# A change to a kernel

A Trainium2 kernel in raw Bass. Each change is traced through the code before it is run; then its result is given, and at the end why.

## The inputs

From the reference program:

~~~python
D_MODEL = 1024
BATCH = 1
SEQ = 512
DEPTH = 2
DEC_BATCH = 1
DEC_SEQ = 64
PAST_LEN = 128
CHUNK = 64
Q_BLOCK = 128
DSA_Q_BLOCK = 32
NORM_EPS = 1e-6
SUBLN_EPS = 1e-5
N_EVEN = (DEPTH + 1) // 2
N_ODD = DEPTH // 2
MLA_HEADS = 8
MLA_NOPE = 128
MLA_ROPE = 64
MLA_V = 128
Q_LORA = 384
KV_LORA = 256
ROPE_THETA = 10000.0
MLA_SCALE = (MLA_NOPE + MLA_ROPE) ** -0.5
DIFF_HEADS = 8
DIFF_DIM = 64
DIFF_SCALE = DIFF_DIM ** -0.5
DIFF_QK = DIFF_HEADS * 2 * DIFF_DIM
DSA_HEADS = 8
DSA_DIM = 128
DSA_W = DSA_HEADS * DSA_DIM
DSA_SCALE = DSA_DIM ** -0.5
IDX_HEADS = 8
IDX_DIM = 64
IDX_SCALE = IDX_DIM ** -0.5 * IDX_HEADS ** -0.5
DSA_TOPK = 256
NUM_BUCKETS = 32
MAX_DISTANCE = 128
REL_HEADS = 8
D_FF = -(-8 * D_MODEL // (3 * 256)) * 256
IN_EVEN = Q_LORA + KV_LORA + MLA_ROPE + 3 * DIFF_QK
SPLIT_EVEN = [Q_LORA, Q_LORA + KV_LORA, Q_LORA + KV_LORA + MLA_ROPE,
              Q_LORA + KV_LORA + MLA_ROPE + DIFF_QK, Q_LORA + KV_LORA + MLA_ROPE + 2 * DIFF_QK]
~~~

The reference program's inputs, by name, type and shape:

~~~text
x_prompt: float32 [1, 512, 1024]
x_sample: float32 [1, 64, 1024]
cache_mla_ckv: float32 [1, 1, 128, 256]
cache_mla_kpe: float32 [1, 1, 128, 64]
cache_diff_k: float32 [1, 1, 128, 8, 128]
cache_diff_v: float32 [1, 1, 128, 8, 128]
cache_dsa_k: float32 [1, 1, 128, 8, 128]
cache_dsa_v: float32 [1, 1, 128, 8, 128]
cache_dsa_kidx: float32 [1, 1, 128, 64]
g_attn_even: float32 [1, 1024]
w_in_even: float32 [1, 1024, 3776]
g_q_lora: float32 [1, 384]
w_q_up: float32 [1, 384, 1536]
g_kv_lora: float32 [1, 256]
w_kv_up: float32 [1, 256, 2048]
lambda_q1: float32 [1, 64]
lambda_k1: float32 [1, 64]
lambda_q2: float32 [1, 64]
lambda_k2: float32 [1, 64]
g_diff_subln: float32 [1, 128]
w_out_even: float32 [1, 2048, 1024]
g_attn_odd: float32 [1, 1024]
w_in_odd: float32 [1, 1024, 3656]
w_out_odd: float32 [1, 1024, 1024]
rel_bias_table: float32 [32, 8]
g_ffn: float32 [2, 1024]
w_gate: float32 [2, 1024, 2816]
w_up: float32 [2, 1024, 2816]
w_down: float32 [2, 2816, 1024]
g_final: float32 [1024]
~~~

## The kernel

This version passes the check below. Parts that the changes do not touch are left out, as marked.

~~~python
import math
from contextlib import ExitStack
import numpy as np
import concourse.bass as bass
from concourse import mybir
F32 = mybir.dt.float32
F32R = mybir.dt.float32r
BF16 = mybir.dt.bfloat16
ALU = mybir.AluOpType
ACT = mybir.ActivationFunctionType
P = 128
D = 1024
DT = D // P
SEQ, DEC, PAST = 512, 64, 128
CHUNK = 64
NT = SEQ + DEC
HALF = NT // 2
NK = NT + PAST
KHALF = NK // 2
QT = SEQ // P
TOK_TILES = QT + 1
NORM_EPS, SUBLN_EPS = 1e-6, 1e-5
HEADS = 8
HD = 128
Q_LORA, KV_LORA, ROPE = 384, 256, 64
QLT, KLT = Q_LORA // P, KV_LORA // P
# ... lines 27 to 39 left out
EVEN_LAT = Q_LORA + KV_LORA + ROPE
ODD_IDX = 3 * HEADS * HD
UNIT = 8 * P
SLOTS_ATTENTION, SLOTS_FFN = 3, 4
AHEAD = 2
BIG = -1.0e30
TAKEN = -3.0e38
BIAS_W = SEQ + DEC + PAST
# ... lines 48 to 52 left out
    def add(self, *name):
        self.index[name] = len(self.names)
        self.names.append(name)
    def at(self, *name):
        return self.index[name]
    def made(self, *name):
        return self.index[name] + 1
def kind_of(h):
    return ("mla", "diff", "dsa")[h // HEADS]
LAYER_HEADS = (range(0, 16), range(16, 24))
# ... lines 63 to 71 stand in the diff
}
SLOTS = 8
def chunks(g):
    if kind_of(g) == "mla":
        total = {"q": QLT, "k": KLT, "v": KLT, "pe": QLT, "ps": QLT}
        return [None if c[0] in ("pe", "ps") and g % 2 else (*c, total[c[0]]) for c in CHUNKS["mla"]]
    return [(*c, DT) for c in CHUNKS["full"]]
# ... lines 79 to 101 stand in the diff
        else:
# ... lines 103 to 109 stand in the diff
            tr.add("kc", g)
            tr.add("k", g)
    def plan_burst(p):
# ... lines 113 to 134 stand in the diff
                tr.add("p", h, s - 2)
            if s == 7 and g is not None and kind_of(g) != "mla":
                tr.add("kc", g)
                tr.add("k", g)
            if c:
# ... lines 140 to 200 stand in the diff
        jobs.add("ckv", i)
    jobs.add("kpe")
    tr.add("cc")
    for t in range(TOK_TILES):
        tr.add("lat", t)
    plan_prologue(0)
    for h in LAYER_HEADS[0]:
# ... lines 208 to 220 stand in the diff
    IDX_TILES = (3, 2, 1, 4)
    for t in IDX_TILES:
        for hh in range(HEADS):
            scores(("i", t, hh), hh % 2)
    plan_prologue(16)
    for h in LAYER_HEADS[1]:
# ... lines 227 to 233 stand in the diff
    unit_dmas = {n: 1 for n in units.names}
    unit_dmas[("kp",)] = 2
    unit_dmas[("ks",)] = 4
    for n in units.names:
# ... lines 238 to 241 left out
    slot_of, before_in_slot, raw_value = {}, {}, {}
    held, run = [None] * SLOTS_FFN, [0] * SLOTS_FFN
    for n in units.names:
        free = range(SLOTS_FFN if n[0] in "gud" else SLOTS_ATTENTION)
        slot = min(free, key=lambda x: -1 if held[x] is None else units.at(*held[x]))
        slot_of[n], before_in_slot[n] = slot, held[slot]
# ... lines 248 to 253 stand in the diff
            turned.add(*n)
    def hidden_made(layer, part):
        return FT * layer + sum(PARTS[:part + 1])
    ctx = ExitStack()
    with ctx:
        base = (nc.sbuf_base + 63) // 64 * 64
        cursor = [base]
        def at(name, shape, dt, offset):
            return nc.alloc_sbuf_tensor_at(name, shape, dt, offset=offset)
# ... lines 263 to 277 left out
        RAW = [sb(f"RAW{i}", [P, UNIT]) for i in range(SLOTS_ATTENTION)]
        WH = [sb(f"WH{i}", [P, UNIT], F32R) for i in range(SLOTS_ATTENTION)]
        WL = [sb(f"WL{i}", [P, UNIT], F32R) for i in range(SLOTS_ATTENTION)]
        own = nc.sbuf_usable_end // 32 * 32 - 3 * size([P, UNIT], F32)
        (raw, wh, wl), e = overlay(own, ("RAW3", [P, UNIT], F32), ("WH3", [P, UNIT], F32R), ("WL3", [P, UNIT], F32R))
# ... lines 283 to 305 left out
        MIXh, MIXl = sb("MIXh", [P, 2, NT], F32R), sb("MIXl", [P, 2, NT], F32R)
# ... lines 307 to 311 left out
        (COS, SIN), end = overlay(second, ("COS", [P, NT], F32), ("SIN", [P, NT], F32))
# ... lines 313 to 321 left out
        (KPEh, KPEl), end = overlay(extras, ("KPEh", [P, NK], F32R), ("KPEl", [P, NK], F32R))
        (MH0, MH1), end2 = overlay(extras, ("MH0", [P, BIAS_W], F32), ("MH1", [P, BIAS_W], F32))
        MH = (MH0, MH1)
        extras2 = max(end, end2)
        (QGh, QGl, CKh, CKl), end = overlay(
            extras2, ("QGh", [P, QLT, NT], F32R), ("QGl", [P, QLT, NT], F32R),
            ("CKh", [P, KLT, NK], F32R), ("CKl", [P, KLT, NK], F32R))
# ... lines 329 to 357 left out
        ACC = [pb("ACC0", 1024), pb("ACC1", 1024)]
# ... lines 359 to 363 left out
        w_hi, w_lo, w_lo_pool, w_used = sem("w_hi"), sem("w_lo"), sem("w_lo_pool"), sem("w_used")
        acc_done, acc_free = sem("acc_done"), sem("acc_free")
        t_done, t_free = sem("t_done"), sem("t_free")
        s_done, s_free = sem("s_done"), sem("s_free")
        job_hi, job_lo = sem("job_hi"), sem("job_lo")
# ... lines 369 to 384 left out
        y_done = sem("y_done")
        lam_dot, lam_exp, lat_ready, lat_root, rb_recip = (
# ... lines 387 to 393 stand in the diff
            return t[:, :].rearrange("p (b c) -> p b c", b=2)[:, :, 0:KHALF]
        def two(t, n=HALF):
# ... lines 396 to 413 left out
        def by_pool(name):
            return len(name) > 1 and name[0] in ("q", "k", "v", "wo") and name[1] >= HEADS
        def lo_made(name):
            upto = units.names[:units.made(*name)]
# ... lines 418 to 423 stand in the diff
        GQ, GKV, GS = 5 * DT, 5 * DT + QLT, 5 * DT + QLT + KLT
        XFIN = DT
        block = ctx.enter_context(nc.Block())
        @block.sync
        def _(sp):
# ... lines 429 to 431 left out
            def unit_loads(name):
# ... lines 433 to 447 left out
                if w in ("q", "k", "v") and kind_of(g) != "mla":
                    src, first = (w_even, EVEN_LAT) if kind_of(g) == "diff" else (w_odd, 0)
# ... lines 450 to 463 left out
            def load_unit(*name):
                raw, loaded = RAW[slot_of[name]], raw_in[slot_of[name]]
                if before_in_slot[name]:
                    sp.wait_ge(*lo_made(before_in_slot[name]))
                if name[0] == "pe":
                    wq = a["w_q_up"][0]
                    half = ROPE // 2
                    for k in range(QLT):
                        rows = wq[k * P:(k + 1) * P, :].rearrange("p (h c) -> p h c", c=HD + ROPE)
                        pe = rows[:, name[1]:name[1] + 2, HD:HD + ROPE]
                        dst = raw[:, k * P:(k + 1) * P].rearrange("p (h c) -> p h c", h=2)
                        dsw = raw[:, (QLT + k) * P:(QLT + k + 1) * P].rearrange("p (h c) -> p h c", h=2)
                        sp.dma_start(dst, pe).then_inc(loaded, 16)
                        sp.dma_start(dsw[:, :, 0:half], pe[:, :, half:ROPE]).then_inc(loaded, 16)
                        sp.dma_start(dsw[:, :, half:ROPE], pe[:, :, 0:half]).then_inc(loaded, 16)
                    return
                for off, n, src in unit_loads(name):
                    sp.dma_start(raw_view(name, off, n), src).then_inc(loaded, 16)
# ... lines 482 to 502 left out
            sp.wait_ge(acc_free, acc.made("vrow"))
            sp.dma_start(scratch["vrow"], VROW[:, :]).then_inc(v_st, 16)
            sp.wait_ge(v_st, 16)
            sp.dma_start(NSK[:, :, :], bass.AP(scratch["vrow"].tensor, 0, [[1, P], [REL, HEADS], [1, SEQ]])).then_inc(v_ld, 16)
            for h in range(HEADS):
                sp.wait_ge(bias_made, h + 1)
                sp.dma_start(scratch["bias"][h], STAGE[h % 2][:, :]).then_inc(bias_st[h % 2], 16)
# ... lines 510 to 512 left out
            sp.wait_ge(acc_free, acc.made("sum", 0))
# ... lines 514 to 516 left out
            def prologue(g):
# ... lines 518 to 520 left out
                else:
                    for w in "qkv":
                        load_unit(w, g)
# ... lines 524 to 544 stand in the diff
                for part, n in enumerate(PARTS):
                    u0 = units.at("g", layer, part, 0)
                    vg = wg.rearrange("(k p) m -> p k m", p=P)
                    vu = wu.rearrange("(k p) m -> p k m", p=P)
                    if part == 0:
                        sp.wait_ge(*lo_made(units.names[u0 - 1]))
# ... lines 551 to 593 left out
        def loop_down(eng, body, layer, part):
            peel = part == len(PARTS) - 1
            with eng.Fori(0, DT // 2 - peel) as i:
                body(i)
            if peel:
# ... lines 599 to 614 stand in the diff
                for m in range(maps(h)):
                    exps.add(h, t, m)
                    exp_before[h, t, m] = last_exp.get(m)
# ... lines 618 to 680 left out
        def split_unit_room(name):
            old = before_in_slot[name]
            if old is None:
                return None
# ... lines 685 to 700 stand in the diff
            def k_tile(out, wh, wl, col, m, xh, xl, first, last, width=HALF):
                lh, ll = wh[:, col:col + m], wl[:, col:col + m]
                for part, (left, right) in enumerate(((lh, xh), (lh, xl), (ll, xh))):
                    for b in range(2):
                        ins = pe.matmul(out[0:m, 512 * b:512 * b + width], left, right[:, b * width:(b + 1) * width],
                                        start=(first and part == 0), stop=(last and part == 2))
                return ins
# ... lines 708 to 712 left out
            def norm_sum(i):
                out = open_pair("sum", i)
                pe.wait_ge(sacc, XFIN * norm_no(i) + XFIN)
                ones_sum(out, SACC).then_inc(acc_done, 1)
            def norm_no(i):
                return i
            def project_x(name, wname, k0, k1, norm, m=P, stride=P):
                out = open_pair(*name) if k0 == 0 else pair(acc.at(*name))
                wh, wl = unit_ready(*wname)
# ... lines 722 to 725 left out
                if k1 == DT:
                    ins.then_inc(acc_done, 1)
# ... lines 728 to 774 left out
            def latent_product(name, wname, first_col, stride, k0, k1, total, xh, xl, width):
                out = open_pair(*name) if k0 == 0 else pair(acc.at(*name))
                wh, wl = unit_ready(*wname)
# ... lines 778 to 811 left out
            def head_scores(h, t):
# ... lines 813 to 820 left out
                for m in range(maps(h)):
# ... lines 822 to 840 left out
                    if kind == "dsa" and t > 0:
                        first, n = sel_cols(t)
# ... lines 843 to 868 left out
            def weighted_values(h):
                out = open_pair("pv", h)
                pe.wait_ge(t_free, tr.made("p", h, QT))
                pe.wait_ge(job_lo, jobs.made("v", h))
# ... lines 873 to 880 left out
                ins.then_inc(acc_done, 1)
            def subnorm_sum(h):
# ... lines 883 to 897 stand in the diff
                    if s < TOK_TILES:
# ... lines 899 to 905 left out
                    if s == 7 and g is not None and kind_of(g) != "mla":
                        keys_to_tokens(g)
# ... lines 908 to 916 stand in the diff
                pe.wait_ge(xg_lo, XFIN * norm + XFIN)
                for part, n in enumerate(PARTS):
                    u0, a0 = units.at("g", layer, part, 0), acc.at("g", layer, part, 0)
                    with pe.Fori(0, n // 2) as i:
                        for j in range(4):
# ... lines 922 to 924 left out
                            wh, wl = WH[slot_at(u0 + j)], WL[slot_at(u0 + j)]
                            for k in range(DT):
                                ins = k_tile(out, wh, wl, k * P, P, XGh[:, k, :], XGl[:, k, :], k == 0, k == DT - 1)
                            ins.then_inc(acc_done, 1)
                    u0, a0, k_half = units.at("d", layer, part, 0, 0), acc.at("d", layer, part, 0), n // 2
                    pe.wait_ge(h_lo, FREE + hidden_made(layer, part))
                    with pe.Fori(0, DT // 2) as i:
                        for j in range(2):
                            out = pair(a0 + j)
                            pe.wait_ge(acc_free, a0 + j - 1 + 2 * i)
                            for half in range(2):
# ... lines 936 to 941 left out
                                ins.then_inc((w_used, acc_done)[half], 1)
            def run_layer_attention(layer):
                for h in LAYER_HEADS[layer]:
                    attention(h)
# ... lines 946 to 952 stand in the diff
                    prepare(g, "pe", 0, QLT)
                    prepare(g, "ps", 0, QLT)
                    prepare(g, "q", 0, QLT)
                    pe.wait_ge(job_lo, jobs.made("ckv", KLT - 1))
# ... lines 957 to 973 left out
            pe.wait_ge(acc_free, acc.made("ki"))
# ... lines 975 to 978 left out
            pe.wait_ge(job_lo, jobs.made("qi", 3))
# ... lines 980 to 1007 left out
                    ins.then_inc(t_done, 1)
# ... lines 1009 to 1016 stand in the diff
                room = split_unit_room(name)
# ... lines 1018 to 1025 stand in the diff
                if name[0] == "v" and kind_of(name[1]) != "mla":
                    act.wait_ge(vc_in, 16 * (name[1] - 7))
                room = job_room(name)
                if room:
                    act.wait_ge(*room)
                act.activation(hi, src, ACT.Copy).then_inc(job_hi, 1)
# ... lines 1032 to 1044 left out
            def root(i):
                act.wait_ge(acc_free, acc.made("sum", i))
# ... lines 1047 to 1049 left out
            act.wait_ge(acc_free, acc.made("gv"))
# ... lines 1051 to 1105 left out
            def turned_hi(h, t):
                out = T[tr.at("p", h, t) % 2]
                act.wait_ge(t_done, tr.made("p", h, t))
                if h:
                    act.wait_ge(acc_done, acc.made("pv", h - 1))
# ... lines 1111 to 1116 left out
            def b_square(h):
                act.wait_ge(acc_free, acc.made("pv", h))
                if h > 8:
                    act.wait_ge(acc_done, acc.made("bs", h - 1))
                act.activation(SQ[:, :], BO[:, h % 2, :], ACT.Square).then_inc(b_sq, 1)
            def b_root(p):
# ... lines 1123 to 1135 stand in the diff
                            store_keys(h)
                    if 2 <= s < 2 + TOK_TILES:
# ... lines 1138 to 1165 stand in the diff
                        begin("wo", h - 1, 1)
                    x_tile(m, norm, GOFF[norm], (acc_free, acc.made("wo", h - 1, m)))
            def ffn(layer):
                norm = 2 * layer + 2
                root(2 * layer + 1)
                for part, n in enumerate(PARTS):
# ... lines 1172 to 1174 left out
                    if part:
                        act.wait_ge(acc_done, acc.made("d", layer, 0, DT - 1))
                    with act.Fori(0, n // 2) as i:
                        for j in range(4):
                            u = u0 + j + AHEAD
                            slot = slot_at(u)
                            act.wait_ge(raw_in[slot], raw_value[units.names[u]] + 16 * i)
                            act.wait_ge(acc_done, a0 + j + 4 * i)
                            act.activation(WH[slot][:, :], RAW[slot][:, :], ACT.Copy).then_inc(w_hi, 1)
# ... lines 1184 to 1191 left out
                    def down(i, is_last=False):
                        for j in range(4):
# ... lines 1194 to 1196 left out
                            else:
                                slot = slot_at(u)
# ... lines 1199 to 1264 left out
        def _(dve):
            steps = [0]
            def link(ins):
                steps[0] += 1
# ... lines 1269 to 1275 stand in the diff
                dve.wait_ge(w_hi, i + 1)
# ... lines 1277 to 1284 stand in the diff
            def times(dst, factor):
                return lambda out: dve.tensor_tensor(two(dst), halves(out), two(factor[:, :]), ALU.mult)
            def add_to_x(m):
                return lambda out: dve.tensor_tensor(two(X[:, m, :]), halves(out), two(X[:, m, :]), ALU.add)
            def x_lo(m, norm):
                gcol = GOFF[norm] + m
                dve.wait_ge(xg_hi, XFIN * norm + m + 1)
                dve.scalar_tensor_tensor(out=XGl[:, m, :], in0=X[:, m, :], scalar=GV[:, gcol:gcol + 1],
                                         in1=XGh[:, m, :].bitcast(F32), op0=ALU.mult, op1=ALU.subtract).then_inc(xg_lo, 1)
            def rstd(i):
                dve.wait_ge(acc_done, acc.made("sum", i))
                dve.tensor_scalar(two(RSTD[:, :]), halves(pair(acc.at("sum", i))), 1.0 / D, NORM_EPS,
                                  ALU.mult, ALU.add).then_inc(acc_free, 1)
# ... lines 1298 to 1302 left out
            dve.wait_ge(acc_done, acc.made("gv"))
            dve.tensor_copy(GV[:, :], pair(acc.at("gv"))[:, 0:NG]).then_inc(acc_free, 1)
            dve.wait_ge(acc_free, acc.made("gv"))
            for m in range(DT):
                dve.wait_ge(acc_done, acc.made("x", m))
                dve.tensor_copy(X[:, m, :], pair(acc.at("x", m))[:, 0:NT]).then_inc(acc_free, 1)
# ... lines 1309 to 1314 left out
            dve.wait_ge(acc_done, acc.made("vrow"))
            dve.tensor_scalar(VROW[:, :], pair(acc.at("vrow"))[0:HEADS, 0:REL], 1.0 / DIFF_SCALE, None, ALU.mult).then_inc(acc_free, 1)
# ... lines 1317 to 1370 left out
                dve.tensor_copy(CKF[0:r, t, :], T[tr.at("lat", t) % 2][0:r, 0:KV_LORA + ROPE]).then_inc(t_free, 1)
# ... lines 1372 to 1428 left out
            def row_maxima(h, t):
# ... lines 1430 to 1434 left out
                for m in range(maps(h)):
# ... lines 1436 to 1444 left out
                    else:
                        bias = MH[h % 2][0:r, SEQ - w:SEQ] if t < QT else MH[h % 2][0:r, SEQ:BIAS_W]
# ... lines 1447 to 1465 left out
            def turned_lo(h, t):
                out = T[tr.at("p", h, t) % 2]
                dve.wait_ge(pt_hi, turned.made("p", h, t))
                if t < QT:
                    dve.tensor_tensor(PTl[:, 0:t + 1, t * P:(t + 1) * P], out[:, 0:(t + 1) * P].rearrange("p (j q) -> p j q", q=P),
                                      PTh[:, 0:t + 1, t * P:(t + 1) * P].bitcast(F32), ALU.subtract).then_inc(t_free, 1)
                else:
                    dve.tensor_tensor(PSl[0:DEC, 0, :], out[0:DEC, 0:DEC], PSh[0:DEC, 0, :].bitcast(F32), ALU.subtract)
# ... lines 1474 to 1480 stand in the diff
                dve.wait_ge(acc_done, acc.made("bs", h))
                if h >= 10:
                    dve.wait_ge(o_norm, 2 * ((h - 8) // 2))
                dve.tensor_scalar(two(RB[:, h % 2, :]), halves(pair(acc.at("bs", h))), 1.0 / HD, SUBLN_EPS,
                                  ALU.mult, ALU.add).then_inc(acc_free, 1)
            def b_reciprocal(h):
                dve.wait_ge(acc_free, acc.made("bs", h))
                dve.reciprocal(RB[:, h % 2, :], RB[:, h % 2, :]).then_inc(rb_recip, 1)
            def b_norm(p):
                dve.wait_ge(rb_sqrt, (p - 8) // 2 + 1)
                for h in (p, p + 1):
# ... lines 1492 to 1505 stand in the diff
                        if h % 16 and kind_of(h - 1) == "diff":
                            b_mean(h - 1)
                    if s == 6 and h % 16 and kind_of(h - 1) == "diff":
                        b_reciprocal(h - 1)
                    if 2 <= s < 2 + TOK_TILES:
                        turned_lo(h, s - 2)
# ... lines 1512 to 1531 stand in the diff
                    b_mean(h)
                    b_reciprocal(h)
                    b_norm(h - 1)
# ... lines 1535 to 1542 left out
            def ffn(layer):
                norm = 2 * layer + 2
                rstd(2 * layer + 1)
                for part, n in enumerate(PARTS):
# ... lines 1547 to 1549 left out
                    with dve.Fori(0, n // 2) as i:
                        for j in range(4):
                            u, q = u0 + j + AHEAD, j // 2
                            slot = slot_at(u)
                            dve.wait_ge(w_hi, u + 1 + 4 * i)
                            dve.tensor_tensor(WL[slot][:, :], RAW[slot][:, :], WH[slot][:, :].bitcast(F32),
                                              ALU.subtract).then_inc(w_lo, 1)
                            dve.wait_ge(acc_done, a0 + j + 1 + 4 * i)
                            if j % 2 == 0:
                                dve.wait_ge(sg_done, FREE + h0 + q - 1 + 2 * i)
                                dve.tensor_tensor(two(G[:, q, :]), halves(pair(a0 + j)), two(RSTD[:, :]), ALU.mult).then_inc(acc_free, 1)
                            else:
                                dve.wait_ge(h_out, FREE + h0 + q - 1 + 2 * i)
                                dve.tensor_tensor(two(U[:, q, :]), halves(pair(a0 + j)), two(RSTD[:, :]), ALU.mult).then_inc(acc_free, 1)
                    def down(i, is_last=False):
                        for j in range(4):
# ... lines 1566 to 1568 left out
                            else:
                                slot = slot_at(u)
# ... lines 1571 to 1621 left out
            dve.tensor_tensor(YK[0:n, 0:NT].rearrange("p (b c) -> p b c", b=2), halves(pair(acc.at("ki")))[0:n],
                              two(RSTD[0:n, :]), ALU.mult).then_inc(acc_free, 1)
# ... lines 1624 to 1633 left out
                dve.tensor_copy(KIF[0:r, t, :], T[tr.at("ki", t) % 2][0:r, 0:n]).then_inc(t_free, 1)
# ... lines 1635 to 1637 left out
            def select(t):
# ... lines 1639 to 1656 left out
                first, n = sel_cols(t)
                dve.tensor_scalar(SEL[0:r, first:first + n], score, 0.5 * (TAKEN + BIG), BIG, ALU.is_gt, ALU.mult).then_inc(sel_done, 1)
# ... lines 1659 to 1677 left out
        def _(pool):
            steps = [0]
            def link(ins):
# ... lines 1681 to 1694 stand in the diff
                pool.tensor_tensor(lo, src, hi.bitcast(F32), ALU.subtract).then_inc(job_lo, 1)
# ... lines 1696 to 1719 left out
            pool.wait_ge(t_free, tr.made("lat", QT))
# ... lines 1721 to 1723 left out
            def load_bias(h):
# ... lines 1725 to 1730 left out
                pool.dma_start(MH[h % 2][:, :], scratch["bias"][h % HEADS]).then_inc(bias_in[h % 2], 16)
# ... lines 1732 to 1736 left out
            def load_cached_values(g):
                pool.wait_ge(job_lo, jobs.made("v", g - 1))
                src = a["cache_diff_v"] if kind_of(g) == "diff" else a["cache_dsa_v"]
                pool.dma_start(VF[:, TOK_TILES, :], src[0, 0, :, g % HEADS, :]).then_inc(vc_in, 16)
            def rope(g):
                pool.wait_ge(acc_free, acc.made("ps", g))
# ... lines 1743 to 1753 stand in the diff
                            load_cached_keys(g)
                    if s == 6:
                        if g is not None and kind_of(g) != "mla":
# ... lines 1757 to 1760 left out
                        if kind_of(h) != "mla" and h + 2 < len(ALL_HEADS):
                            load_bias(h + 2)
                    if c and c[2] == c[3] and c[0] in ("q", "k"):
# ... lines 1764 to 1781 stand in the diff
                add_squares(norm)
            def ffn(layer):
                for part, n in enumerate(PARTS):
                    h0 = hidden_made(layer, part) - n
                    with pool.Fori(0, n // 2) as i:
                        for q in range(2):
# ... lines 1788 to 1792 left out
                            pool.tensor_tensor(HHl[:, bass.ds(2 * i + q, 1), :].rearrange("p a n -> p (a n)"), HF[:, q, :],
                                               HHh[:, bass.ds(2 * i + q, 1), :].rearrange("p a n -> p (a n)").bitcast(F32),
                                               ALU.subtract).then_inc(h_lo, 1)
# ... lines 1796 to 1825 left out
def _constants():
    f = np.float32
    pos = np.concatenate([np.arange(SEQ), PAST + np.arange(DEC)]).astype(f)
    half = ROPE // 2
# ... lines 1830 to 1841 left out
def kernel(**inputs):
# ... lines 1843 to 1851 left out
    for group, n in rows.items():
        for name, cols, _ in [("y", D, None)] + _TOKEN_OUTS:
            key = f"{name}_{group}"
            outs[key] = nc.dram_tensor(f"out_{key}_dram", (n, cols), F32, kind="ExternalOutput").ap()
    scratch = {"vrow": nc.dram_tensor("bias_row", (HEADS, REL), F32, kind="Internal").ap(),
               "bias": nc.dram_tensor("bias_tiles", (HEADS, P, BIAS_W), F32, kind="Internal").ap()}
# ... lines 1858 to 1860 left out
    for group, n in rows.items():
# ... lines 1862 to 1864 left out
~~~

## The check

Each version is built for the chip and then run in the instruction-level simulator with its race detector on. The run must end, and the outputs must be finite and agree with the reference within bounds. A version can fail by a data race, a semaphore race, a deadlock, NaN or inf, wrong values, a read of memory that it has not written, or a refusal by the build. The simulator fills memory that was never written with NaN and refuses most reads of bytes that still belong to an earlier tile.

## Change 1, to the kernel above

~~~diff
--- before.py
+++ after.py
@@ -63,9 +63,19 @@
 ALL_HEADS = range(24)
 def last_of_layer(h):
     return h in (15, 23)
-def burst_pair(h):
+def finished_pair(h):
     first = 0 if h < 16 else 16
     return h - 2 if h % 2 == 0 and h > first else None
+def out_tile(h, s):
+    first = 0 if h < 16 else 16
+    p = h - 2 - h % 2
+    if p < first:
+        return None
+    if kind_of(p) == "diff":
+        return (p, s) if h % 2 else None
+    if h % 2:
+        return (p, s + DT // 2) if s < DT // 2 else None
+    return (p, s - 2) if 2 <= s < 2 + DT // 2 else None
 CHUNKS = {
     "mla": [("q", 0, 1), ("q", 1, 2), ("q", 2, 3), ("k", 0, 1), ("k", 1, 2), ("v", 0, 2), ("pe", 0, 3), ("ps", 0, 3)],
     "full": [("q", 0, 3), ("q", 3, 6), ("q", 6, 8), ("k", 0, 3), ("k", 3, 6), ("k", 6, 8), ("v", 0, 4), ("v", 4, 8)],
@@ -79,23 +89,34 @@
 def build(nc, a, outs, scratch):
     units, acc, tr, sc, jobs = Order(), Order(), Order(), Order(), Order()
     unit_cols, unit_end = {}, {}
+    begins = []
+    used_up = set()
+    acc_pair, acc_prev, last_user = {}, {}, {}
     s_bank, s_prev = {}, {}
-    def unit(*name, cols=UNIT, end=None):
+    def unit(*name, cols=UNIT, end=None, in_slot=False):
         units.add(*name)
         unit_cols[name] = cols
         unit_end[name] = end
+        if not in_slot:
+            begins.append((name, units.at(*name), set(units.names[:-1])))
+            used_up.update(units.names[:-1])
+    def group(*name, use=None):
+        acc_pair[name] = use if use is not None else 1 - acc_pair.get(acc.names[-1] if acc.names else None, 1)
+        acc.add(*name)
+        acc_prev[name] = last_user.get(acc_pair[name])
+        last_user[acc_pair[name]] = acc.made(*name)
     def scores(name, bank, last={}):
         sc.add(*name)
         s_bank[name] = bank
         s_prev[name] = last.get(bank)
         last[bank] = sc.made(*name)
     def plan_prep(g, what):
-        acc.add(what, g)
+        group(what, g)
     def plan_prologue(g):
         if kind_of(g) == "mla":
             unit("pe", g, cols=2 * QLT * P, end=("ps", g))
-            acc.add("pe", g)
-            acc.add("ps", g)
+            group("pe", g)
+            group("ps", g)
             jobs.add("pe", g)
             unit("q", g, cols=QLT * P, end=("q", g))
             unit("kv", g, cols=2 * KLT * P, end=("v", g))
@@ -103,7 +124,7 @@
             for w in "qkv":
                 unit(w, g, end=(w, g))
         for w in "qkv":
-            acc.add(w, g)
+            group(w, g)
         jobs.add("q", g)
         jobs.add("k", g)
         if kind_of(g) != "mla":
@@ -113,22 +134,26 @@
         for half in range(2):
             unit("wo", p, half, end=("wo", p, 4 * half + 3))
         for m in range(DT):
-            acc.add("wo", p, m)
+            group("wo", p, m)
     def plan_attention(h):
         k = kind_of(h)
         g = None if last_of_layer(h) else h + 1
+        p = finished_pair(h)
+        LONG, SHORT = 0, 1
         for s in range(SLOTS):
+            finished = []
             c = chunks(g)[s] if g is not None else None
             if s < TOK_TILES:
                 for m in range(2 if k == "diff" else 1):
                     scores(("s", h, s, m), m if k == "diff" else s % 2)
-            if s == 0 and h % 16 and kind_of(h - 1) != "diff":
-                jobs.add("o", h - 1)
+            if s == 0 and p is not None and kind_of(p) != "diff":
+                jobs.add("o", p)
+                jobs.add("o", p + 1)
             if s == 1:
                 tr.add("v", h)
                 tr.add("v5", h)
                 if h % 16 and kind_of(h - 1) == "diff":
-                    acc.add("bs", h - 1)
+                    group("bs", h - 1, use=SHORT)
             if s == 2:
                 jobs.add("v", h)
             if 2 <= s < 2 + TOK_TILES:
@@ -140,61 +165,69 @@
                 what, k0, k1, total = c
                 if k0 == 0 and what not in ("v", "ps") or (k0 == 0 and what == "v" and kind_of(g) != "mla"):
                     if kind_of(g) != "mla":
-                        unit(what, g, end=(what, g))
+                        unit(what, g, end=(what, g), in_slot=True)
                     elif what == "q":
-                        unit("q", g, cols=QLT * P, end=("q", g))
+                        unit("q", g, cols=QLT * P, end=("q", g), in_slot=True)
                     elif what == "k":
-                        unit("kv", g, cols=2 * KLT * P, end=("v", g))
+                        unit("kv", g, cols=2 * KLT * P, end=("v", g), in_slot=True)
                     else:
-                        unit("pe", g, cols=2 * QLT * P, end=("ps", g))
+                        unit("pe", g, cols=2 * QLT * P, end=("ps", g), in_slot=True)
                 if k1 == total:
-                    acc.add(what, g)
+                    group(what, g, use=LONG)
+                    if kind_of(g) != "mla":
+                        finished.append((what, g))
+                    elif what in ("q", "v", "ps"):
+                        finished.append(({"v": "kv", "ps": "pe"}.get(what, what), g))
                     if what in ("q", "k"):
                         jobs.add(what, g)
                     if what == "ps":
                         jobs.add("pe", g)
-        acc.add("pv", h)
-        if burst_pair(h) is not None:
-            p = burst_pair(h)
-            if kind_of(p) == "diff":
-                jobs.add("o", p)
-                jobs.add("o", p + 1)
-            plan_burst(p)
+            if out_tile(h, s):
+                pair_out, m = out_tile(h, s)
+                if m % 4 == 0:
+                    unit("wo", pair_out, m // 4, end=("wo", pair_out, m + 3), in_slot=True)
+                if m % 4 == 3:
+                    finished.append(("wo", pair_out, m // 4))
+                group("wo", pair_out, m, use=SHORT)
+            begins.append((("slot", h, s), len(units.names) - 1, set(used_up)))
+            used_up.update(finished)
+        group("pv", h, use=SHORT)
+        if p is not None and kind_of(p) == "diff":
+            jobs.add("o", p)
+            jobs.add("o", p + 1)
     def plan_tail(h):
         if kind_of(h) == "diff":
-            acc.add("bs", h)
-            jobs.add("o", h - 1)
-            jobs.add("o", h)
-        else:
-            jobs.add("o", h)
+            group("bs", h)
+        jobs.add("o", h - 1)
+        jobs.add("o", h)
         plan_burst(h - 1)
     def plan_ffn(layer):
-        acc.add("sum", 2 * layer + 1)
+        group("sum", 2 * layer + 1)
         for part, n in enumerate(PARTS):
             for m in range(n):
                 unit("g", layer, part, m, end=("g", layer, part, m))
-                acc.add("g", layer, part, m)
+                group("g", layer, part, m)
                 unit("u", layer, part, m, end=("u", layer, part, m))
-                acc.add("u", layer, part, m)
+                group("u", layer, part, m)
             for m in range(DT):
                 unit("d", layer, part, m, 0, cols=n // 2 * P)
                 unit("d", layer, part, m, 1, cols=n // 2 * P, end=("d", layer, part, m))
-                acc.add("d", layer, part, m)
-    acc.add("gv")
+                group("d", layer, part, m)
+    group("gv")
     for m in range(DT):
-        acc.add("x", m)
-    acc.add("vrow")
+        group("x", m)
+    group("vrow")
     for h in range(HEADS):
-        acc.add("bias", h)
-    acc.add("sum", 0)
+        group("bias", h)
+    group("sum", 0)
     for i in range(QLT + KLT):
         unit("lat", i, end=("lat", i))
-        acc.add("lat", i)
+        group("lat", i)
     for w in ("kp", "ks"):
         unit(w, end=(w,))
-        acc.add(w)
-    acc.add("qsum")
-    acc.add("ksum")
+        group(w)
+    group("qsum")
+    group("ksum")
     for i in range(QLT):
         jobs.add("qg", i)
     for i in range(KLT):
@@ -208,13 +241,13 @@
         plan_attention(h)
     plan_tail(15)
     plan_ffn(0)
-    acc.add("sum", 2)
+    group("sum", 2)
     for i in range(4):
         unit("qi", i, end=("qi", i))
-        acc.add("qi", i)
+        group("qi", i)
         jobs.add("qi", i)
     unit("ki", cols=DT * (IDX_DIM + HEADS), end=("ki",))
-    acc.add("ki")
+    group("ki")
     tr.add("kic")
     for t in range(TOK_TILES):
         tr.add("ki", t)
@@ -227,7 +260,7 @@
         plan_attention(h)
     plan_tail(23)
     plan_ffn(1)
-    acc.add("sum", 4)
+    group("sum", 4)
     for t in range(TOK_TILES):
         for c in range(2):
             tr.add("y", t, c)
@@ -248,6 +281,16 @@
         held[slot] = n
         run[slot] += 16 * unit_dmas[n]
         raw_value[n] = run[slot]
+    splits, nxt = {}, AHEAD
+    for place, last_begun, used in begins:
+        splits[place] = []
+        while (nxt < len(units.names) and nxt <= last_begun + AHEAD
+               and (before_in_slot[units.names[nxt]] is None or before_in_slot[units.names[nxt]] in used)):
+            splits[place].append(units.names[nxt])
+            nxt += 1
+    for i, name in enumerate(units.names):
+        if name[0] in "gu" or (name[0] == "d" and name[2] == 0):
+            assert splits[name] == [units.names[i + AHEAD]]
     turned = Order()
     for n in tr.names:
         if n[0] in ("p", "kc", "cc", "kic"):
@@ -387,7 +430,7 @@
             sem(n) for n in ("lam_dot", "lam_exp", "lat_ready", "lat_root", "rb_recip"))
         STAGE = (YK, YV)
         def pair(n):
-            return ACC[n % 2]
+            return ACC[acc_pair[acc.names[n]]]
         def halves(t):
             return t[:, :].rearrange("p (b c) -> p b c", b=2)[:, :, 0:HALF]
         def khalves(t):
@@ -418,6 +461,14 @@
             return (w_lo_pool if by_pool(name) else w_lo), sum(by_pool(n) == by_pool(name) for n in upto)
         def lo_count(u):
             return sum(not by_pool(n) for n in units.names[:u + 1])
+        def unit_begin(begin, g, chunk):
+            if chunk is None or chunk[1]:
+                return
+            what = chunk[0]
+            if kind_of(g) != "mla" or what in ("q", "pe"):
+                begin(what, g)
+            elif what == "k":
+                begin("kv", g)
         def slot_at(u):
             return slot_of[units.names[u]]
         GOFF = {0: 0, 1: DT, 2: 2 * DT, 3: 3 * DT, 4: 4 * DT}
@@ -524,21 +575,10 @@
             def attention(h):
                 g = None if last_of_layer(h) else h + 1
                 for s in range(SLOTS):
-                    c = chunks(g)[s] if g is not None else None
-                    if c:
-                        what, k0 = c[0], c[1]
-                        if kind_of(g) != "mla":
-                            if k0 == 0:
-                                load_unit(what, g)
-                        elif what == "q" and k0 == 0:
-                            load_unit("q", g)
-                        elif what == "k" and k0 == 0:
-                            load_unit("kv", g)
-                        elif what == "pe":
-                            load_unit("pe", g)
-                if burst_pair(h) is not None:
-                    for half in range(2):
-                        load_unit("wo", burst_pair(h), half)
+                    if g is not None:
+                        unit_begin(load_unit, g, chunks(g)[s])
+                    if out_tile(h, s) and out_tile(h, s)[1] % 4 == 0:
+                        load_unit("wo", out_tile(h, s)[0], out_tile(h, s)[1] // 4)
             def ffn(layer):
                 wg, wu, wd = a["w_gate"][layer], a["w_up"][layer], a["w_down"][layer]
                 done = 0
@@ -599,16 +639,6 @@
                 body(DT // 2 - 1, True)
         def used_halves(layer, part):
             return DT * (len(PARTS) * layer + part)
-        def unit_begin(begin, g, chunk):
-            what, k0 = chunk[0], chunk[1]
-            if k0:
-                return
-            if kind_of(g) != "mla":
-                begin(what, g)
-            elif what in ("q", "pe"):
-                begin(what, g)
-            elif what == "k":
-                begin("kv", g)
         exps, exp_before, last_exp = Order(), {}, {}
         for h in ALL_HEADS:
             for t in range(TOK_TILES):
@@ -685,16 +715,12 @@
             if unit_end[old] is None:
                 return w_used, sum(1 for n in units.names[:units.made(*old)] if unit_end[n] is None)
             return acc_done, acc.made(*unit_end[old])
-        def next_unit(*name):
-            i = units.at(*name) + AHEAD
-            return units.names[i] if i < len(units.names) else None
         @block.tensor
         def _(pe):
             def open_pair(*name):
-                n = acc.at(*name)
-                if n >= 2:
-                    pe.wait_ge(acc_free, n - 1)
-                return pair(n)
+                if acc_prev[name]:
+                    pe.wait_ge(acc_free, acc_prev[name])
+                return pair(acc.at(*name))
             def unit_ready(*name):
                 pe.wait_ge(*lo_made(name))
                 return WH[slot_of[name]], WL[slot_of[name]]
@@ -883,15 +909,14 @@
                 out = open_pair("bs", h)
                 pe.wait_ge(b_sq, h - 7)
                 ones_sum(out, SQ).then_inc(acc_done, 1)
-            def burst(p):
-                for m in range(DT):
-                    out = open_pair("wo", p, m)
-                    wh, wl = unit_ready("wo", p, m // 4)
-                    if m == 0:
-                        pe.wait_ge(job_lo, jobs.made("o", p + 1))
-                    for k in range(2):
-                        ins = k_tile(out, wh, wl, k * 4 * P + (m % 4) * P, P, MIXh[:, k, :], MIXl[:, k, :], k == 0, k == 1)
-                    ins.then_inc(acc_done, 1)
+            def output_tile(p, m):
+                out = open_pair("wo", p, m)
+                wh, wl = unit_ready("wo", p, m // 4)
+                if m == 0:
+                    pe.wait_ge(job_lo, jobs.made("o", p + 1))
+                for k in range(2):
+                    ins = k_tile(out, wh, wl, k * 4 * P + (m % 4) * P, P, MIXh[:, k, :], MIXl[:, k, :], k == 0, k == 1)
+                ins.then_inc(acc_done, 1)
             def attention(h):
                 g = None if last_of_layer(h) else h + 1
                 for s in range(SLOTS):
@@ -908,9 +933,9 @@
                     if g is not None and chunks(g)[s]:
                         what, k0, k1, _ = chunks(g)[s]
                         prepare(g, what, k0, k1)
+                    if out_tile(h, s):
+                        output_tile(*out_tile(h, s))
                 weighted_values(h)
-                if burst_pair(h) is not None:
-                    burst(burst_pair(h))
             def ffn(layer):
                 norm = 2 * layer + 1
                 norm_sum(norm)
@@ -946,7 +971,8 @@
                 h = LAYER_HEADS[layer][-1]
                 if kind_of(h) == "diff":
                     subnorm_sum(h)
-                burst(h - 1)
+                for m in range(DT):
+                    output_tile(h - 1, m)
             def prologue(g):
                 if kind_of(g) == "mla":
                     pe.wait_ge(job_lo, jobs.made("qg", QLT - 1))
@@ -1009,8 +1035,6 @@
         @block.scalar
         def _(act):
             def unit_hi(name):
-                if name is None:
-                    return
                 n = unit_cols[name]
                 slot = slot_of[name]
                 act.wait_ge(raw_in[slot], raw_value[name])
@@ -1018,8 +1042,9 @@
                 if room:
                     act.wait_ge(*room)
                 act.activation(WH[slot][:, 0:n], RAW[slot][:, 0:n], ACT.Copy).then_inc(w_hi, 1)
-            def begin(*name):
-                unit_hi(next_unit(*name))
+            def begin(*place):
+                for name in splits[place]:
+                    unit_hi(name)
             def job(*name):
                 src, hi, _ = job_of(name)
                 act.wait_ge(*job_source(name))
@@ -1123,13 +1148,16 @@
                 act.wait_ge(rb_recip, p - 8 + 2)
                 act.activation(RB[:, :, :], RB[:, :, :], ACT.Sqrt).then_inc(rb_sqrt, 1)
             def attention(h):
-                g = None if last_of_layer(h) else h + 1
+                g, p = None if last_of_layer(h) else h + 1, finished_pair(h)
                 for s in range(SLOTS):
                     c = chunks(g)[s] if g is not None else None
                     if s < TOK_TILES:
                         exponents(h, s)
-                    if s == 0 and h % 16:
-                        b_square(h - 1) if kind_of(h - 1) == "diff" else job("o", h - 1)
+                    if s == 0 and h % 16 and kind_of(h - 1) == "diff":
+                        b_square(h - 1)
+                    if s == 0 and p is not None and kind_of(p) != "diff":
+                        job("o", p)
+                        job("o", p + 1)
                     if s == 2:
                         job("v", h)
                         if kind_of(h) != "mla":
@@ -1138,28 +1166,21 @@
                         turned_hi(h, s - 2)
                     if s == 7 and g is not None and kind_of(g) != "mla":
                         cached_keys_hi(g)
-                    if c:
-                        unit_begin(begin, g, c)
+                    begin("slot", h, s)
                     if c and c[2] == c[3] and c[0] in ("q", "k"):
                         job(c[0], g)
                     if c and c[0] == "ps":
                         job("pe", g)
-                if burst_pair(h) is not None:
-                    p = burst_pair(h)
-                    if kind_of(p) == "diff":
-                        b_root(p)
-                        job("o", p)
-                        job("o", p + 1)
-                    begin("wo", p, 0)
-                    begin("wo", p, 1)
+                if p is not None and kind_of(p) == "diff":
+                    b_root(p)
+                    job("o", p)
+                    job("o", p + 1)
             def tail(h, norm):
                 if kind_of(h) == "diff":
                     b_square(h)
                     b_root(h - 1)
-                    job("o", h - 1)
-                    job("o", h)
-                else:
-                    job("o", h)
+                job("o", h - 1)
+                job("o", h)
                 begin("wo", h - 1, 0)
                 for m in range(DT):
                     if m == 4:
@@ -1269,7 +1290,7 @@
                 ins.then_inc(chain, 1)
                 dve.wait_ge(chain, steps[0])
             def unit_lo(name):
-                if name is None or by_pool(name):
+                if by_pool(name):
                     return
                 i = units.at(*name)
                 n = unit_cols[name]
@@ -1277,8 +1298,9 @@
                 slot = slot_of[name]
                 dve.tensor_tensor(WL[slot][:, 0:n], RAW[slot][:, 0:n], WH[slot][:, 0:n].bitcast(F32),
                                   ALU.subtract).then_inc(w_lo, 1)
-            def begin(*name):
-                unit_lo(next_unit(*name))
+            def begin(*place):
+                for name in splits[place]:
+                    unit_lo(name)
             def evacuate(name, write):
                 dve.wait_ge(acc_done, acc.made(*name))
                 write(pair(acc.at(*name))).then_inc(acc_free, 1)
@@ -1474,7 +1496,7 @@
                     dve.tensor_tensor(PSl[:, 1, :], out[:, DEC:2 * DEC], PSh[:, 1, :].bitcast(F32), ALU.subtract).then_inc(t_free, 1)
             def take_output(h):
                 dve.wait_ge(acc_done, acc.made("pv", h))
-                if h >= 2 and h % 16 not in (0, 1):
+                if h % 16 >= 2:
                     dve.wait_ge(job_lo, jobs.made("o", h - 2))
                 dve.tensor_copy(BO[:, h % 2, :], pair(acc.at("pv", h))[:, 0:NT]).then_inc(acc_free, 1)
             def b_mean(h):
@@ -1492,14 +1514,14 @@
                     dve.scalar_tensor_tensor(out=BO[:, h % 2, :], in0=BO[:, h % 2, :], scalar=GSUB[:, 0:1],
                                              in1=RB[:, h % 2, :], op0=ALU.mult, op1=ALU.mult).then_inc(o_norm, 1)
             def attention(h):
-                g = None if last_of_layer(h) else h + 1
+                g, p = None if last_of_layer(h) else h + 1, finished_pair(h)
                 for s in range(SLOTS):
                     c = chunks(g)[s] if g is not None else None
                     if 1 <= s < 1 + TOK_TILES:
                         normalise(h, s - 1)
                     if s < TOK_TILES:
                         row_maxima(h, s)
-                    if s == 0 and h % 16 and burst_pair(h - 1) is None:
+                    if s == 0 and h % 16:
                         take_output(h - 1)
                     if s == 1:
                         take_values(h)
@@ -1512,20 +1534,13 @@
                     if s == 7 and g is not None and kind_of(g) != "mla":
                         cached_keys_lo(g)
                         take_keys(g)
-                    if c:
-                        unit_begin(begin, g, c)
+                    begin("slot", h, s)
                     if c and c[2] == c[3]:
                         write_projection(g, c[0])
-                if burst_pair(h) is not None:
-                    p = burst_pair(h)
-                    if kind_of(p) == "diff":
-                        b_norm(p)
-                    take_output(h)
-                    begin("wo", p, 0)
-                    for m in range(DT):
-                        if m == 4:
-                            begin("wo", p, 1)
-                        evacuate(("wo", p, m), add_to_x(m))
+                    if out_tile(h, s):
+                        evacuate(("wo", *out_tile(h, s)), add_to_x(out_tile(h, s)[1]))
+                if p is not None and kind_of(p) == "diff":
+                    b_norm(p)
             def tail(h, norm):
                 take_output(h)
                 if kind_of(h) == "diff":
@@ -1681,14 +1696,13 @@
                 steps[0] += 1
                 ins.then_inc(pchain, 1)
                 pool.wait_ge(pchain, steps[0])
-            def begin(*name):
-                name = next_unit(*name)
-                if name is None or not by_pool(name):
-                    return
-                slot, n = slot_of[name], unit_cols[name]
-                pool.wait_ge(w_hi, units.made(*name))
-                pool.tensor_tensor(WL[slot][:, 0:n], RAW[slot][:, 0:n], WH[slot][:, 0:n].bitcast(F32),
-                                   ALU.subtract).then_inc(w_lo_pool, 1)
+            def begin(*place):
+                for name in splits[place]:
+                    if by_pool(name):
+                        slot, n = slot_of[name], unit_cols[name]
+                        pool.wait_ge(w_hi, units.made(*name))
+                        pool.tensor_tensor(WL[slot][:, 0:n], RAW[slot][:, 0:n], WH[slot][:, 0:n].bitcast(F32),
+                                           ALU.subtract).then_inc(w_lo_pool, 1)
             def job(*name):
                 src, hi, lo = job_of(name)
                 pool.wait_ge(job_hi, jobs.made(*name))
@@ -1743,11 +1757,12 @@
                 pool.tensor_tensor(YQ[:, :], YQ[:, :], YK[:, 0:NT], ALU.add).then_inc(rope_sum, 1)
                 job("pe", g)
             def attention(h):
-                g = None if last_of_layer(h) else h + 1
+                g, p = None if last_of_layer(h) else h + 1, finished_pair(h)
                 for s in range(SLOTS):
                     c = chunks(g)[s] if g is not None else None
-                    if s == 0 and h % 16 and kind_of(h - 1) != "diff":
-                        job("o", h - 1)
+                    if s == 0 and p is not None and kind_of(p) != "diff":
+                        job("o", p)
+                        job("o", p + 1)
                     if s == 2:
                         job("v", h)
                         if g is not None and kind_of(g) != "mla":
@@ -1764,18 +1779,12 @@
                         job(c[0], g)
                     if c and c[0] == "ps":
                         rope(g)
-                    if c:
-                        unit_begin(begin, g, c)
-                if burst_pair(h) is not None:
-                    p = burst_pair(h)
-                    if kind_of(p) == "diff":
-                        job("o", p)
-                        job("o", p + 1)
-                    begin("wo", p, 0)
-                    begin("wo", p, 1)
+                    begin("slot", h, s)
+                if p is not None and kind_of(p) == "diff":
+                    job("o", p)
+                    job("o", p + 1)
             def tail(h, norm):
-                if kind_of(h) == "diff":
-                    job("o", h - 1)
+                job("o", h - 1)
                 job("o", h)
                 begin("wo", h - 1, 0)
                 begin("wo", h - 1, 1)
~~~

### Trace

1. Hunks in order.
- `burst_pair` becomes `finished_pair`, and `out_tile(h, s)` assigns output tiles to slots.
- `build` gains `begins`, `used_up`, `acc_pair`, `acc_prev`. `unit` takes `in_slot`, and `group` replaces `acc.add`, choosing an ACC pair.
- `plan_attention`: projections on LONG = pair 0; `bs`, `wo`, `pv` on SHORT = pair 1; "o" jobs move to h = p+2; a `begins` record per slot.
- `plan_tail`, `plan_ffn` and the top-level plans call `group`.
- New `splits` table with an assert; `pair(n)` reads `acc_pair`; `unit_begin` moves.
- SP: `wo` loads go into slots. PE: `open_pair` waits `acc_prev`, and `output_tile` runs per slot.
- ACT, DVE and Pool: `begin(*place)` walks `splits[place]`; job order and the position of `take_output` shift.

2. Output tiles. For h=2, p=0: tiles 0..3 at s=2..5. For h=3, p=0: tiles 4..7 at s=0..3. For h=11, p=8: tiles 0..7 at s=0..7. For h=15, p=12; pair 14 goes to the tail. For h=18 and 19, p=16; for h=23, p=20, and pair 22 goes to the tail. Every pair gets eight tiles once.

3. Does the ACC order match on PE and DVE? In a slot the plan has `bs`, then the projection, then `wo`. PE ends with `prepare` then `output_tile`. DVE has `b_mean` at s=1, then `write_projection`, then `evacuate(("wo", ...))`. The counts of `acc_done` and `acc_free` line up.

4. Can a long projection lose its pair? q for h+1 opens at s=0 on pair 0, and its index is given at s=2. Between these only SHORT groups are planned, on pair 1, so `last_user` of pair 0 is the same at both places. pe at s=6 and ps at s=7 share pair 0. ps waits `acc_prev` = made("pe"), which DVE frees in slot 6.

5. FFN loops use `pair(a0 + j)` with periods 4 and 2, and wait for `acc_free` a0+j-1. `group` with no `use` alternates from the preceding group, and `sum` sits before g, so a0-2 has a0's pair. This closes.

6. BO: is `take_output(10)` at h=11, s=0 late enough? It waits `job_lo` for ("o", 8), which is issued at the end of h=10 after `b_norm(8)`. PE's wo(8,0) then waits for pv(10) to be freed. Of PE, DVE needs pv(10) and scores(11,0), both issued earlier. There is no cycle. For the MLA heads, `job("o", p + 1)` at s=0 of p+2 follows DVE's `take_output(h - 1)` in that slot. The lines of `job_room` that guard MIX are left out.

7. Weight splits. Unit indices at the start: lat 0..4 are 0-4, kp 5, ks 6, pe0 7, q0 8, kv0 9. Attention(0) has g=1. In `chunks(1)` the pe/ps entries are None because g is odd, so the units are q1 = 10 (s=0) and kv1 = 11 (s=3). Attention(1) has g=2: q2 = 12 (s=0), kv2 = 13 (s=3), pe2 = 14 (s=6). `out_tile` gives None for h=0 and 1, as p = -2.

8. Physical slots: `min(free, key=...)` takes an empty slot or the one with the oldest unit, over three slots. That is round robin: kv0 (9) in slot 0, q1 (10) in slot 1, kv1 (11) in slot 2, q2 (12) in slot 0. Hence `before_in_slot[q2]` = kv0.

9. When does kv0 enter `used_up`? `unit` outside slots runs `used_up.update(units.names[:-1])`, which leaves out the unit just added. Adding q0 brings in pe0, and adding kv0 brings in q0. kv0 itself would enter at the next non-slot unit. `plan_prologue` ends with groups, jobs and transposes only, all printed, and `plan_attention(0)` follows directly. Every unit in `plan_attention` has `in_slot=True`. Does `finished` add it? It receives ("kv", g) at the v chunk of g = h+1, so g is at least 1. kv0 is never added there.

10. Run the `splits` loop.
- Place ("kv", 0): last_begun 9, limit 11. q1 needs pe0 and kv1 needs q0; the recorded set is names[:-1], which holds both. By then at the latest q1 and kv1 are taken, and `nxt` = 12.
- Slots (0, 0..7): last_begun 10 then 11, limit 12 or 13. `before_in_slot[q2]` = kv0 is not in `used`, so the loop stops at 12.
- Slot (1, 0): last_begun 12, same test, same stop.
- Middle trip, slot (7, s): kv0 still absent, `nxt` = 12.
- The next non-slot unit is ("wo", 14, 0) from `plan_tail(15)`. Its set is all earlier names, so the whole backlog from q2 on falls on that place.

11. Does the assert catch this in the build? It looks only at g, u and the first d half. After wo(14,0) the loop has caught up to last_begun+2, wo(14,1) adds one, and each FFN unit then adds the one two ahead. It does not look at the attention slots, so it passes for layer 0.

12. Follow it at run time. ACT's `begin("slot", 1, 0)` walks an empty list, and so do DVE's and Pool's. q2 is MLA, so its low half is DVE's, on `w_lo`. SP loads q2's RAW, since kv0's split is complete. PE in attention(1), s=0, calls `prepare(2, "q", 0, 1)`. The body of that product, `latent_product`, calls `unit_ready(*wname)`, which does `pe.wait_ge(*lo_made(name))`. For q2 the count is that of units 0..12, but only 12 increments, for units 0..11, were made.

13. Can anything later on ACT and DVE supply the thirteenth increment? It is in `begin("wo", 14, 0)` in `tail`, after attention(1) through attention(15). ACT must pass `exponents(1, t)` and `turned_hi(1, t)`, and DVE `row_maxima(1, t)`. These need score and transpose products that PE issues behind its stuck wait, and PE issues in order. SP and Pool hold no increment of `w_lo`. So PE waits for DVE, and DVE waits for PE.

14. Would layer 1 have the same gap? `plan_prologue(16)` leaves out v16 likewise, but execution does not get there.

15. Weighing: the accumulator pairing and the moved output jobs hold on the printed lines. The missing kv0 in `used_up` is fixed by program order and does not depend on timing. Everything before head 1 runs normally, and no earlier race was found. The forecast is a hang in attention(1), slot 0, with PE on `w_lo` for the q unit of head 2.

Verdict before the run: it deadlocks (chance of passing: 4 in 100).

### Result

The version deadlocked.

~~~text
DeadlockException: Deadlock detected!
simulate(): machine quiescent with 43 timeline(s) still parked — deadlock:
  core 0 I-10285: parked on SemWait { wait: SyncWait { sync_type: semaphore, id: 146, ant_name: Some("neg_max"), wait_mode: sem_ge_imm, wait_value: Some(7), wait_reg: None }, receive_overhead_ns: 4 }
  core 0 I-12878: parked on SemWait { wait: SyncWait { sync_type: semaphore, id: 112, ant_name: Some("s_done"), wait_mode: sem_ge_imm, wait_value: Some(7), wait_reg: None }, receive_overhead_ns: 11 }
  core 0 I-1523: parked on SemWait { wait: SyncWait { sync_type: semaphore, id: 105, ant_name: Some("w_lo"), wait_mode: sem_ge_imm, wait_value: Some(13), wait_reg: None }, receive_overhead_ns: 29 }
  core 0 I-16313: parked on SemWait { wait: SyncWait { sync_type: semaphore, id: 114, ant_name: Some("job
~~~

## Trying a fix

Steps 9 to 12 found it. Line I-1523 waits for `w_lo` >= 13, the count for q2 (unit 12). The `neg_max` and `s_done` waits for 7 fit stalled head 1 score work. A repair must put each prologue's last unit, kv0 or v16, into `used_up`.

~~~diff
--- before.py
+++ after.py
@@ -126,4 +126,5 @@
         for w in "qkv":
             group(w, g)
+        used_up.update(units.names)
         jobs.add("q", g)
         jobs.add("k", g)
~~~

Now q2 is split at slot (0, 0), and v17 at slot (16, 0), after PE's prologue products. Recounting three-slot reuse through both layers puts every later split in an earlier slot than its product, and the FFN assert still holds. No buffer or count grows. The risk is a fault behind the hang, most likely in the left-out `job_room` lines or in the moved output work, which this run would reach for the first time. Chance of passing: 82 in 100.

The patched version passed the check.

The run confirms that the hang is gone and that no second fault shows in the check; the patched version was not run on a chip. The patch cures the fault: the missing splits are now issued in slots, and `split_unit_room` keeps its waits. It gives up no overlap and no part of the change. The non-slot branch of `unit` could be mended instead, by dropping `[:-1]` from `used_up.update(units.names[:-1])`. The line's effect on v16 was not tested alone.

## Why change 1 failed

The deciding rule comes from the code: a wait needs its increments issued by engines not themselves stuck behind it. Before the change, `next_unit` tied each split to the unit `AHEAD` places earlier and consulted no used set, so the last prologue unit could not block the list. A chip would hang too; the Trainium skill's page "Debugging Trainium Hangs" lists unsatisfiable semaphore waits as a cause of hangs.

The trace in hindsight. The forecast was right. Steps 9, 10 and 12 decide it and hold; the count of increments made in step 12 is counted from the plan, not read from the message. One detail in step 11 is false: in the assert, `name[2]` of a d unit is its part, not its half, so the assert covers g, u and both halves of every d unit of part 0. That does not change the forecast, since the assert still skips the attention slots. The path from `prepare` to `latent_product` in step 12 rests on left-out lines, as does the gate and up loop's `acc_free` wait in step 5; only the down loop's is printed. The result settles that the assert in step 11 lets the build through. The second gap, v16 in step 14, was not reached in the failing run; the patched version lacks it, because the added line runs in each prologue.

To carry over. When a planner table decides which place issues a producer step, check that every resource whose last use is planned before the first slot, the last prologue unit above all, is in the table's "used" set by then, and check that each producer lands before its first consumer.
